# A change to a kernel

A Trainium2 kernel in raw Bass. Each change is traced through the code before it is run; then its result is given, and at the end why.

## The inputs

From the reference program:

~~~python
D_MODEL = 1024
BATCH = 1
SEQ = 512
DEPTH = 2
GRID_W = 64
CTX_LEN = 256
EPS = 1e-6
CONV_DIM = 512
CONV_WIDTH = 31
MLSTM_HEADS = 4
MLSTM_QK = 64
MLSTM_V = 128
MLSTM_CHUNK = 64
AB_SIZES = (CONV_DIM, CONV_DIM, MLSTM_HEADS * MLSTM_QK, MLSTM_HEADS * MLSTM_QK,
            MLSTM_HEADS * MLSTM_V, MLSTM_HEADS * MLSTM_V, 4 * MLSTM_HEADS)
AB_IN = sum(AB_SIZES)
AB_OUT = CONV_DIM + MLSTM_HEADS * MLSTM_V
MLA_HEADS = 16
MLA_Q_LORA = 512
MLA_KV_LORA = 256
MLA_NOPE = 64
MLA_ROPE = 32
MLA_V = 64
MLA_QK = MLA_NOPE + MLA_ROPE
MLA_IN = MLA_Q_LORA + MLA_KV_LORA + MLA_ROPE
ROPE_BASE = 10000.0
ATTN_BLOCK = 128
FFN_DIM = 2816
FFN_CONV_WIDTH = 3
DA_HEADS = 4
DA_HEAD_DIM = 64
DA_V_DIM = 2 * DA_HEAD_DIM
DA_QK = 2 * DA_HEADS * DA_HEAD_DIM
DA_WIDTH = DA_HEADS * DA_V_DIM
DIL_GROUPS = ((128, 1), (512, 4), (2048, 16))
DB_HEADS = 8
DB_HEAD_DIM = 64
DB_WIDTH = DB_HEADS * DB_HEAD_DIM
N_BRANCH = 2
FFN_HIDDEN = -(-8 * D_MODEL // (3 * 256)) * 256
Q_BLOCK = 128
def setup_inputs(seed=0):
    out = dict(first_inputs(seed))
    for name, value in second_inputs(seed + 1).items():
        if name != "x":
            out[name + "_2"] = value
    return out
def setup_inputs(seed=0):
    import zlib
    import numpy as np
    out = dict(_drawn_inputs(seed))
    spreads = {}
    factors = {'ab_ln_b': 4.162,
     'mla_q_norm': 8.0,
     'mla_q_gain': 8.0,
     'mla_k_gain': 8.0,
     'ffn_conv_b': 4.343}
    for name, (base, spread) in spreads.items():
        noise = np.random.default_rng([zlib.crc32(name.encode()), seed]).standard_normal(out[name].shape)
        drawn = base * np.exp(spread * noise) if base else spread * noise
        out[name] = jnp.asarray(drawn.astype(out[name].dtype))
    for name, factor in factors.items():
        out[name] = (out[name] * factor).astype(out[name].dtype)
    return out
~~~

## The kernel

This version passes the check below. Parts that the changes do not touch are left out, as marked.

~~~python
from contextlib import ExitStack
import concourse.bass as bass
import numpy as np
from concourse import mybir
F32 = mybir.dt.float32
F32R = mybir.dt.float32r
ACT = mybir.ActivationFunctionType
ALU = mybir.AluOpType
AX_X = mybir.AxisListType.X
P = 128
D = 1024
KD = D // P
T, C = 512, 256
TC = T + C
SLOTS = 3
# ... lines 16 to 60 left out
G_MLA = [_take(7), _take(3)]
# ... lines 62 to 94 left out
def program(nc, stream, ada, xT, cT, cond, lam, pcol, cmat, trope, brope, bmask, out):
    with ExitStack() as ctx:
# ... lines 97 to 118 left out
        with nc.sbuf_tensor("arena", [P, ARENA], F32) as arena:
# ... lines 120 to 127 left out
        bank = [pB[:, 0:512], pB[:, 512:1024], pB2[:, :]]
# ... lines 129 to 147 left out
        def col(name, i=0, parts=slice(0, P)):
            return pc[parts, _cols[name] + i:_cols[name] + i + 1]
# ... lines 150 to 165 left out
        chunk_done = sem("chunk_done")
        evac = [sem(f"evac{b}") for b in range(SLOTS)]
# ... lines 168 to 173 left out
        sq_ready, sq_used, rt_ready, rstd_ready = sem("sq_ready"), sem("sq_used"), sem("rt_ready"), sem("rstd_ready")
# ... lines 175 to 203 left out
        def pe_wait_chunk(pe, g):
            pe.wait_ge(lo_ready, v(g + 1))
            pe.wait_ge(evac[g % SLOTS], v(g // SLOTS + 1))
# ... lines 207 to 213 left out
        def wt(s, kt, c0=0, c1=P):
# ... lines 215 to 217 left out
        def rows(hi, lo, width, kt, c0, c1, base=0):
# ... lines 219 to 239 left out
        def act_hi_part(act, g):
            if not (isinstance(g, Lin) and g.a) and v(g) >= G_ALL:
                return
            s = g % SLOTS
            act.wait_ge(raw_full[s], v((g // SLOTS + 1) * 16))
            act.wait_ge(chunk_done, v(g + 1))
            act.activation(w_hi[:, s, :], w_raw[:, s, :], ACT.Copy).then_inc(hi_ready, 1)
        def done(g):
            return v(g + (1 + SLOTS))
        def ev(g):
            return evac[g % SLOTS], v(g // SLOTS + 2)
        H, B = (h_hi, h_lo), (b_hi, b_lo)
        XH, XB = (xh_hi, xh_lo), (xb_hi, xb_lo)
        ctx_bank = [pT[:, 0:C], pT[:, 512:512 + C], pO[:, 0:C]]
        def act_square(act, name, kt, src, n, ready=None):
            c = NORMS.index(name)
            base = N_BASE[c]
            if ready is not None:
                act.wait_ge(*ready)
            if base + kt >= 2:
                act.wait_ge(sq_used, base + kt - 1)
            act.activation(sq[:, kt % 2, 0:n], src(kt), ACT.Square).then_inc(sq_ready, 1)
# ... lines 262 to 303 left out
        def act_high(act, name, kt, n, width, shift, dst):
            act.wait_ge(nt_ready, N_BASE[NORMS.index(name)] + kt + 1)
            o = dst[2] + kt * width
            if shift is None:
                act.activation(dst[0][:, o:o + n], nt[:, kt % 3, 0:n], ACT.Copy).then_inc(nhi_ready, 1)
            else:
                act.activation(dst[0][:, o:o + n], nt[:, kt % 3, 0:n], ACT.Identity, bias=shift(kt)).then_inc(nhi_ready, 1)
# ... lines 311 to 346 left out
        def dve_norm(dve, name, src, n, width, gain, shift=None, dst=None):
            for kt in range(N_KT[NORMS.index(name)] + 1):
                dve_norm_tile(dve, name, kt, src, n, width, gain, shift, dst)
# ... lines 350 to 451 left out
        cq, ckv = view(0, 4, T), view(2048, 2, TC)
# ... lines 453 to 459 left out
        def pe_out(pe, g0, src, width, n, kts=KD, ready=None):
# ... lines 461 to 488 left out
        def act_out(act, g0, made=2):
            items(act, KD + 2 - made, SLOTS, lambda m: act_hi_part(act, m + (g0 + made)))
        def dve_residual(dve, g0, m, dst, n, layer, part, stream_):
            dve.wait_ge(chunk_done, done(m + g0))
            src = pO[:, :] if g0 in (G_MLAOUT, G_ABOUT[0]) and m == 0 else bank[(m + g0) % SLOTS][:, 0:n]
            dve.scalar_tensor_tensor(dst[:, m, :], src, modc(layer, part, m, stream_), dst[:, m, :],
                                     ALU.mult, ALU.add).then_inc(evac[(m + g0) % SLOTS], 1)
# ... lines 496 to 540 left out
        def act_joint_ffn(act):
            for p, (j0, nj) in enumerate(PIECES):
                g0 = g_piece(0, p)
                if p:
                    act.wait_ge(chunk_done, done(g0 - 1))
                def body(j, made=False):
# ... lines 547 to 550 left out
                    act.wait_ge(chunk_done, done(g))
                    act.wait_ge(conv_ready, v(j + 1))
                    act.activation(gpad[:, s, 1:1 + T], bank[g % SLOTS][:, 0:T], ACT.Copy)
                    act.activation(gpad_c[:, s, 1:1 + C], ctx_bank[g % SLOTS], ACT.Copy).then_inc(evac[g % SLOTS], 1)
# ... lines 555 to 558 left out
                    act.wait_ge(*ev(g + 1))
# ... lines 560 to 567 left out
        def dve_joint_ffn(dve):
            for p, (j0, nj) in enumerate(PIECES):
                g0 = g_piece(0, p)
                if p:
                    dve.wait_ge(chunk_done, done(g0 - 1))
                def body(j):
# ... lines 574 to 577 left out
                    dve.wait_ge(*ev(g))
# ... lines 579 to 587 left out
                    dve.wait_ge(chunk_done, done(g + 1))
                    dve.wait_ge(act_lo, v(j + 1))
                    dve.tensor_tensor(vbuf[:, s, :], bank[(g + 1) % SLOTS][:, 0:T], cl, ALU.mult)
                    dve.tensor_tensor(vbuf_c[:, s, :], ctx_bank[(g + 1) % SLOTS], cc, ALU.mult).then_inc(evac[(g + 1) % SLOTS], 1)
# ... lines 592 to 595 left out
                def out_body(m):
                    g = m + (g0 + 2 * nj)
                    dve.wait_ge(chunk_done, done(g))
# ... lines 599 to 601 left out
                    dve.scalar_tensor_tensor(cm_, ctx_bank[g % SLOTS], modd(0, 5, m, 1), cm_, ALU.mult, ALU.add
                                             ).then_inc(evac[g % SLOTS], 1)
# ... lines 604 to 640 left out
        def act_ffn(act, call, n, conv, post=None):
            for p, (j0, nj) in enumerate(PIECES):
                g0 = g_piece(call, p)
                if p:
                    act.wait_ge(chunk_done, done(g0 - 1))
                def body(j, made=False):
# ... lines 647 to 650 left out
                    if conv:
                        act.wait_ge(chunk_done, done(g))
                        act.wait_ge(conv_ready, v(j + (call * F_TILES + 1)))
                        act.activation(gpad[:, s, 1:1 + n], bank[g % SLOTS][:, 0:n], ACT.Copy).then_inc(evac[g % SLOTS], 1)
# ... lines 655 to 657 left out
                    else:
                        act.wait_ge(*ev(g))
                        act.activation(cbuf[:, s, 0:n], cbuf[:, s, 0:n], ACT.Silu).then_inc(gelu_ready, 1)
                        act_hi_part(act, g + 3)
                    act.wait_ge(*ev(g + 1))
# ... lines 663 to 673 left out
        def dve_ffn(dve, call, n, conv, layer, out_body, last_body, last_norm):
            for p, (j0, nj) in enumerate(PIECES):
                g0 = g_piece(call, p)
                if p:
                    dve.wait_ge(chunk_done, done(g0 - 1))
                def body(j):
# ... lines 680 to 682 left out
                    if conv:
                        w = [dcol("ffn_w", j + (layer * 3 + i) * F_TILES) for i in range(3)]
                        dve.wait_ge(*ev(g))
# ... lines 686 to 693 left out
                    else:
                        dve.wait_ge(chunk_done, done(g))
                        dve.wait_ge(act_lo, v(J + 1))
                        dve.tensor_tensor(cbuf[:, s, 0:n], bank[g % SLOTS][:, 0:n], rstd, ALU.mult).then_inc(evac[g % SLOTS], 1)
                        dve.wait_ge(gelu_ready, v(J + 1))
                    dve.wait_ge(chunk_done, done(g + 1))
                    dve.wait_ge(act_lo, v(J + 1))
                    dve.tensor_tensor(vbuf[:, s, 0:n], bank[(g + 1) % SLOTS][:, 0:n], cbuf[:, s, 0:n], ALU.mult).then_inc(evac[(g + 1) % SLOTS], 1)
# ... lines 702 to 711 left out
        def residual_body(dve, dst, n, layer, stream_):
            def body(p, g0, m):
                dve.wait_ge(chunk_done, done(m + g0))
                xm = dst[:, dyn(m, 1), :].rearrange("p a b -> p (a b)")
                dve.scalar_tensor_tensor(xm, bank[(m + g0) % SLOTS][:, 0:n], modd(layer, 5, m, stream_), xm,
                                         ALU.mult, ALU.add).then_inc(evac[(m + g0) % SLOTS], 1)
            return body
        f_whole = sem("f_whole")
        def f_body(dve, l):
            def body(p, g0, m):
                dve.wait_ge(chunk_done, done(m + g0))
                fm = f[:, dyn(m, 1), :].rearrange("p a b -> p (a b)")
                if p == 0:
                    dve.tensor_copy(fm, bank[(m + g0) % SLOTS][:, :]).then_inc(evac[(m + g0) % SLOTS], 1)
                elif p + 1 < len(PIECES):
                    dve.tensor_tensor(fm, bank[(m + g0) % SLOTS][:, :], fm, ALU.add).then_inc(evac[(m + g0) % SLOTS], 1)
                else:
                    dve.tensor_tensor(fm, bank[(m + g0) % SLOTS][:, :], fm, ALU.add).then_inc(f_whole, 1)
                    dve.wait_ge(f_whole, v(m + (l * KD + 1)))
                    dve.tensor_tensor(fm, fm, rstd, ALU.mult).then_inc(evac[(m + g0) % SLOTS], 1)
# ... lines 732 to 749 left out
        def pe_gates(pe, i):
            if i == 1:
                pe.wait_ge(*ev(G_QKVO[0]))
                pe.wait_ge(*ev(G_QKVO[1]))
# ... lines 754 to 851 left out
        def dve_taps(dve, s, a, b):
            w = NTOK[s]
            for n in range(a, b):
                pair, m = divmod(n, TAPS)
                k = TAP_ORDER[m]
                for e in range(2):
# ... lines 858 to 860 left out
                    if m == 0:
                        dve.wait_ge(*ev(G_GLU[s] + 2 * j + 1))
# ... lines 863 to 911 left out
        def dve_ln_scale(dve, s):
            c = NORMS.index(LN[s])
            dve.wait_ge(rstd_ready, c + 1)
            for kt in range(CT):
                dve.scalar_tensor_tensor(u_at(s)(kt), u_at(s)(kt), col("ln_g", kt), ln_rstd[s], ALU.mult, ALU.mult).then_inc(nt_ready, 1)
            for kt in range(CT):
                dve.wait_ge(nt_ready, N_BASE[c] + kt + 1)
                dve.tensor_scalar(u_at(s)(kt), u_at(s)(kt), col("ln_b", kt), None, ALU.add).then_inc(ln_affine, 1)
# ... lines 920 to 933 left out
        expo = [flat(attT)[:, i * TC:(i + 1) * TC] for i in range(2)] + [under[:, 0, 1024:1024 + TC]]
        hflat = [under[:, 2, 0:TC], hsum[:, :, :].rearrange("p a b -> p (a b)")]
# ... lines 936 to 1009 left out
        def pe_mlstm(pe):
            pe.wait_ge(padded, 1)
            pe.wait_ge(ncm_ready, 1)
            for i in range(10, 13):
                pe.wait_ge(*ev(G_QKVO[1] + i))
# ... lines 1015 to 1030 left out
        def pe_about_part(pe, e, kt):
            s = (G_ABOUT[0] + e) % SLOTS
            last = pe_three(pe, about_bank(e), [(wt(s, kt), rows(*H, T, kt, 0, T))], kt == 0, kt == KD - 1)
            if kt == KD - 1:
                last.then_inc(chunk_done, 1)
        def pe_about(pe):
# ... lines 1037 to 1052 left out
            for m in range(SLOTS, KD):
                pe_chunk(pe, g + m, H, T, T)
            pe_added_sums(pe, "ffn_lat", T)
        def act_bias_rows(act, q):
# ... lines 1057 to 1059 left out
            act.activation(nbig[q % 2], half_of("N", q)[:, 0:TC], ACT.Copy).then_inc(ml_nb, 1)
# ... lines 1061 to 1084 left out
        def act_head_high(act, h):
            act.wait_ge(hs_val, h + 1)
            o = CT + h
            act.activation(h_hi[:, o * T:o * T + T], hflat[h % 2][:, C:TC], ACT.Copy).then_inc(hs_hi, 1)
            act.activation(b_hi[:, o * C:o * C + C], hflat[h % 2][:, 0:C], ACT.Copy).then_inc(hs_hi, 1)
        def act_mlstm(act):
# ... lines 1091 to 1094 left out
            for m in range(STEPS):
# ... lines 1096 to 1107 left out
                if m == 7:
                    act_hi_part(act, G_ABOUT[0] + 2)
                if m == STEPS - 3:
                    act.wait_ge(mod_ready, n_ada // KD)
                    for kt in range(2):
                        act_ln_high(act, 0, kt, H, T)
            act.wait_ge(ml_pv, STEPS)
            for kt in range(2, CT):
                act_ln_high(act, 0, kt, H, T)
# ... lines 1117 to 1120 left out
            for kt in range(CT):
                act_ln_high(act, 1, kt, B, C)
# ... lines 1123 to 1139 left out
                last = dve.scalar_tensor_tensor(pk, half_of("S", m)[:, a * P:b * P], QK_M ** -0.5, pk, ALU.mult, ALU.mult)
# ... lines 1141 to 1166 left out
        def dve_head_value(dve, h):
            dve.wait_ge(hs_turned, h + 1)
            dve.scalar_tensor_tensor(hflat[h % 2], half_of("F", h)[:, 0:TC], col("head_gain", h), sig_o[:, h, :], ALU.mult, ALU.mult
                                     ).then_inc(hs_val, 1)
        def dve_head_low(dve, h):
            o = CT + h
            dve.wait_ge(hs_hi, 2 * h + 1)
            dve.tensor_tensor(h_lo[:, o * T:o * T + T], hflat[h % 2][:, C:TC], h_hi[:, o * T:o * T + T].bitcast(F32), ALU.subtract).then_inc(hs_lo, 1)
            dve.wait_ge(hs_hi, 2 * h + 2)
            dve.tensor_tensor(b_lo[:, o * C:o * C + C], hflat[h % 2][:, 0:C], b_hi[:, o * C:o * C + C].bitcast(F32), ALU.subtract).then_inc(hs_lo, 1)
        def dve_mlstm(dve, link):
            dve_bias_diag(dve, 0)
            for m in range(STEPS):
# ... lines 1180 to 1203 left out
                if m >= STEPS - 2:
                    dve_ln_low(dve, 0, m - (STEPS - 2), H, T)
            for kt in range(2, CT):
                dve_ln_low(dve, 0, kt, H, T)
# ... lines 1208 to 1212 left out
            for kt in range(CT):
                dve_ln_low(dve, 1, kt, B, C)
        SRC = ((H, T), (B, C))
        def pe_glu(pe, s, first=0):
            items(pe, 2 * CT - first, SLOTS, lambda m: pe_chunk(pe, m + G_GLU[s], *SRC[s], NTOK[s]), first)
        def pe_glu_first(pe):
            for e in range(2):
                pe_wait_chunk(pe, G_GLU[0] + e)
            for kt in range(KD):
# ... lines 1222 to 1224 left out
                for e in range(2):
                    last = pe_three(pe, bank[e][:, :], [(wt(e, kt), rows(*H, T, kt, 0, T))], kt == 0, kt == KD - 1)
# ... lines 1227 to 1229 left out
            pe_chunk(pe, G_GLU[0] + 2, H, T, T)
# ... lines 1231 to 1234 left out
        def pe_qkvo(pe, s):
            src, width = SRC[s]
            for i in range(13):
                pe_chunk(pe, G_QKVO[s] + i, src, width, NTOK[s])
                if 5 < i <= 9:
                    k = s * HEADS_M + i - 6
                    pe.wait_ge(*ev(G_QKVO[s] + i - 1))
# ... lines 1242 to 1255 left out
        def act_sigmoid(act, g):
            act.wait_ge(chunk_done, done(g))
            act.activation(sig_g[g // 2 % 3][:, 0:T], bank[g % SLOTS][:, 0:T], ACT.Sigmoid).then_inc(evac[g % SLOTS], 1)
        def act_glu_first(act):
            g = G_GLU[0]
            xct, ctx_ready = tile_of(xc, C), (ctx_in, 16)
            act.wait_ge(lam_sums, 2 * LAYERS)
            for kt in range(KD):
                act_high(act, "mix_lat", kt, T, T, lambda k: modc(0, 0, k, 0), (*H, 0))
                if kt < 4:
                    act_strip_square(act, "mix_ctx", kt, xct, C, ctx_ready)
            act_hi_part(act, g + 2)
            for kt in range(4, KD - 1):
                act_strip_square(act, "mix_ctx", kt, xct, C, ctx_ready)
            act_hi_part(act, g + 3)
# ... lines 1271 to 1273 left out
            act_hi_part(act, g + 4)
            act_sigmoid(act, g + 2)
            act_hi_part(act, g + 5)
            act_root(act, "mix_ctx", C)
            for kt in range(KD):
                act_high(act, "mix_ctx", kt, C, C, lambda k: modc(0, 0, k, 1), (*B, 0))
        def act_glu(act, s, first=0):
            n = NTOK[s]
            for j in range(first, CT):
                g = G_GLU[s] + 2 * j
                act_hi_part(act, g + 2)
                act.wait_ge(chunk_done, done(g))
                if s * CT + j >= 3:
                    gp = g - 6 if j >= 3 else G_GLU[0] + 2 * (CT + j - 3)
                    act.wait_ge(*ev(gp + 1))
                act.activation(sig_g[(s * CT + j) % 3][:, 0:n], bank[g % SLOTS][:, 0:n], ACT.Sigmoid).then_inc(evac[g % SLOTS], 1)
                act_hi_part(act, g + 3)
        def dve_glu(dve, s, first=0, last=CT):
            n = NTOK[s]
            for j in range(first, last):
# ... lines 1294 to 1298 left out
                dve.wait_ge(*ev(g))
                dve.wait_ge(chunk_done, done(g + 1))
                dve.tensor_tensor(up[s][:, j, PADW:PADW + n], bank[(g + 1) % SLOTS][:, 0:n], sig_g[(s * CT + j) % 3][:, 0:n], ALU.mult
                                  ).then_inc(evac[(g + 1) % SLOTS], 1)
        def act_qkvo(act, s):
            n, c0 = NTOK[s], SEQ0[s]
            for i in range(13):
                g = G_QKVO[s] + i
                act_hi_part(act, g + 2)
                act.wait_ge(chunk_done, done(g))
                b = bank[g % SLOTS][:, 0:n]
                if i == 0:
                    act.activation(grow[:, c0:c0 + n], b[0:40, :], ACT.Identity, bias=col("gate_row", 0, slice(0, 40))).then_inc(evac[g % SLOTS], 1)
                elif i < 5:
                    act.activation((qm if i < 3 else km)[:, (i - 1) % 2, c0:c0 + n], b, ACT.Copy).then_inc(evac[g % SLOTS], 1)
                elif i < 9:
                    if s * HEADS_M + i >= 7:
                        act.wait_ge(vm_turned, s * HEADS_M + i - 6)
                    act.activation(vfeat[(i - 5) % 2][:, 0:n], b, ACT.Copy).then_inc(evac[g % SLOTS], 1)
                else:
                    act.activation(sig_o[:, i - 9, c0:c0 + n], b, ACT.Sigmoid).then_inc(evac[g % SLOTS], 1)
# ... lines 1320 to 1338 left out
        knope, krope = view(4608, TC), hsum[:, :, :].rearrange("p a b -> p (a b)")
        k_wide = view(7424, 4, TC)
# ... lines 1341 to 1344 left out
        k_rstd = flat(attA)[:, 0:TC]
        PART = (slice(0, C), slice(C, TC))
# ... lines 1347 to 1352 left out
        def o_place(p):
            return B if p < PAIRS_A // 2 else H
# ... lines 1355 to 1366 left out
        kr_sq, kr_step, max_ready, scores_seen = sem("kr_sq"), sem("kr_step"), sem("max_ready"), sem("scores_seen")
# ... lines 1368 to 1416 left out
        def pe_chunk_used(pe, g):
            pe.sem_inc(chunk_done, 1)
            if g < G_MLAOUT - SLOTS or g % SLOTS != 2:
                pe.sem_inc(evac[g % SLOTS], 1)
        def pe_turn(pe, turn):
# ... lines 1422 to 1432 left out
            elif what == "K":
                g = g_keys(n)
                pe_wait_chunk(pe, g)
                pe_three(pe, dst, [(wt(g % SLOTS, n % 2 * 2 + kt), rows(h_hi, h_lo, TC, kt, C, TC)) for kt in range(2)]).then_inc(k_proj, 1)
            elif what == "C":
                g = g_keys(n)
                pe_three(pe, dst[:, 0:C], [(wt(g % SLOTS, n % 2 * 2 + kt), rows(h_hi, h_lo, TC, kt, 0, C)) for kt in range(2)]).then_inc(k_proj, 1)
            elif what == "V":
                g = g_keys(2 * (n // 3))
                wv = [tuple(w_[:, g % SLOTS, 512 + kt * 256:768 + kt * 256] for w_ in (w_hi, w_lo)) for kt in range(2)]
                for t in (n % 3 * 2, n % 3 * 2 + 1):
                    last = pe_three(pe, dst[:, t % 2 * 256:t % 2 * 256 + 256],
                                    [(rows(h_hi, h_lo, TC, kt, t * P, (t + 1) * P), wv[kt]) for kt in range(2)])
# ... lines 1446 to 1448 left out
                r = ROPE_A[0][0]
                part = dst if n else dst[:, 0:C]
                pe.matmul(part, ones[r, :], rope_sum[n][r, :], start=True, stop=True).then_inc(rope_summed, 1)
            elif what == "SQ":
                pe.wait_ge(q_sq, 2 * n + 2)
                for e in range(2):
                    rows_of = (const("upto")[:, QK_A - 1:QK_A], const("from")[:, ROPE:ROPE + 1])[e]
                    for t in range(TB):
# ... lines 1457 to 1463 stand in the diff
                pe.wait_ge(k_total, 2 * n + 2)
                pe.matmul(dst[:, 0:C], by_pair, hsq_k[0], start=True, stop=True).then_inc(k_sum, 1)
            elif what == "AV":
                pe.wait_ge(a_ca, 8 * n + 8)
                pe.wait_ge(a_cd, 8 * n + 8)
                pe.wait_ge(va_copied, 3 * (n // 2) + 3)
                for kt in range(6):
                    for e in range(2):
# ... lines 1472 to 1483 left out
        def pe_unit_scores(pe, u):
# ... lines 1485 to 1492 left out
            for a, b in ((0, 512), (512, TC)):
# ... lines 1494 to 1516 left out
        def pe_mla_heads(pe):
            for turn in FIRST_TURNS:
                if turn == ("Q", 0):
                    pe.wait_ge(*ev(G_MLA[1] + 1))
                    pe.wait_ge(nlo_ready, norm_done("cq"))
                if turn == ("Q", 1):
                    pe_norm(pe, "ckv_ctx", C)
                if turn == ("K", 0):
                    pe.wait_ge(nlo_ready, norm_done("ckv_lat"))
                if turn == ("C", 0):
                    pe.wait_ge(nlo_ready, norm_done("ckv_ctx"))
# ... lines 1528 to 1553 left out
        def act_unit_exp(act, u):
# ... lines 1555 to 1559 left out
            act.activation(attP[:, u % 2, :], score[u % 2][:, 0:TC], ACT.Exp, bias=anm[:, u % 4:u % 4 + 1], scale=q_col(u),
# ... lines 1561 to 1566 left out
        def act_turn(act, turn):
# ... lines 1568 to 1570 left out
            if what == "Q":
# ... lines 1572 to 1576 left out
                act.activation(qraw[n % 2][r, :], src[r, :], ACT.Copy, scale=col("q_gain", n % 2, r))
                act.activation(hsq_q[n % 2], src, ACT.Square).then_inc(q_sq, 1)
            elif what == "K":
# ... lines 1580 to 1582 left out
                act.activation(knope[:, C:TC], src, ACT.Copy, scale=col("k_gain"))
                act.activation(hsq_k[1], src, ACT.Square).then_inc(k_sq, 1)
            elif what == "C":
                act.wait_ge(k_proj, 2 * n + 2)
                act.activation(knope[:, 0:C], src[:, 0:C], ACT.Copy, scale=col("k_gain"))
# ... lines 1588 to 1596 left out
            elif what == "SK":
                act.wait_ge(k_sum, 2 * n + 1)
                act.wait_ge(k_scaled, 2 * n)
                act.activation(k_rstd[:, C:TC], src, ACT.Ln, **w).then_inc(k_ln, 1)
# ... lines 1601 to 1617 left out
        def act_rope_squares(act, part, ready):
            r = ROPE_A[0][0]
            act.wait_ge(*ready)
            act.activation(rope_sum[part][r, :], krope[r, PART[part]], ACT.Square).then_inc(kr_sq, 1)
# ... lines 1622 to 1628 left out
            r = ROWS_A[n % 2]
            act.wait_ge(k_scaled, n + 1)
            act.activation(mla_k[r, n % 2, :], k_wide[r, 2 + n % 2, :], ACT.Copy).then_inc(k_high, 1)
        def act_mla_heads(act):
            for turn in FIRST_TURNS:
                act_turn(act, turn)
                if turn == ("Q", 0):
                    act_root(act, "ckv_ctx", C)
# ... lines 1637 to 1643 stand in the diff
                if turn == ("SQ", 0):
                    act_key_high(act, 0)
            act_unit_exp(act, 0)
            act_unit_exp(act, 1)
            act_key_high(act, 1)
            act_hi_part(act, G_HEADS + 3)
            for p in range(PAIRS_A):
                n, g = 2 * p + 2, G_HEADS + 3 * (p // 2)
                for s, beside in enumerate(turns_beside(p)):
# ... lines 1653 to 1662 left out
                    if p + 1 < PAIRS_A:
# ... lines 1664 to 1667 left out
                        if p % 2 and s == 4:
                            act_hi_part(act, g + 6)
                        if p % 2 == 0 and s in (4, 6):
                            act_hi_part(act, g + (4 if s == 4 else 5))
# ... lines 1672 to 1675 left out
        def dve_unit_max(dve, u):
            p = u % 4
            dve.wait_ge(a_s, u + 1)
            dve.tensor_reduce(amx[:, p:p + 1], score[u % 2][:, 0:TC], AX_X, ALU.max).then_inc(max_ready, 1)
# ... lines 1680 to 1687 left out
        def dve_query_turn(dve, n):
# ... lines 1689 to 1694 left out
            dve.scalar_tensor_tensor(mt1[r, :], src[r2, :], col("q_gain", b, r2), sinm[r2, :], ALU.mult, ALU.mult)
            dve.scalar_tensor_tensor(qraw[b][r, :], src[r, :], col("q_gain", b, r), cosm[r, :], ALU.mult, ALU.mult).then_inc(q_step, 1)
# ... lines 1697 to 1705 left out
        def dve_key_scale(dve, n):
# ... lines 1707 to 1712 left out
            dve.wait_ge(kr_step, 7)
# ... lines 1714 to 1736 left out
            dve.tensor_tensor(o_place(p)[1][:, o], o_row, o_place(p)[0][:, o].bitcast(F32), ALU.subtract).then_inc(o_lo, 1)
        def dve_mla_const(dve):
            dve.memset(by_pair[0:64, 0:64], 1.0)
            dve.memset(by_pair[0:64, 64:P], 0.0)
            dve.memset(by_pair[64:P, 0:64], 0.0)
            dve.memset(by_pair[64:P, 64:P], 1.0).then_inc(kr_step, 1)
        def dve_rope_keys(dve):
            r, r2, kr = slice(NOPE, QK_A), slice(QK_A, P), krope
# ... lines 1745 to 1754 stand in the diff
            dve.wait_ge(kr_sq, 2)
            dve.tensor_scalar(kr[r, 0:C], kr[r, 0:C], col("k_gain", 1, r), None, ALU.mult).then_inc(kr_step, 1)
            dve.wait_ge(kr_step, 5)
            dve.tensor_copy(kr[0:ROPE, :], kr[r, :])
            dve.tensor_copy(kr[QK_A:P, :], kr[r, :]).then_inc(kr_step, 1)
            dve.wait_ge(kr_step, 6)
# ... lines 1761 to 1770 stand in the diff
            dve_key_scale(dve, 0)
            dve_key_scale(dve, 1)
            dve_key_low(dve, 0)
            dve_query_turn(dve, 2)
            dve_unit_max(dve, 0)
            dve_unit_max(dve, 1)
            dve_key_low(dve, 1)
            dve_query_rope(dve, 2)
            for p in range(PAIRS_A):
# ... lines 1780 to 1782 left out
                if p + 1 == PAIRS_A:
                    dve.wait_ge(av_scaled, PAIRS_A - 1)
                    dve.sem_inc(evac[2], 1)
# ... lines 1786 to 1814 left out
        def pe_mla_in(pe):
            lat, ctx_ = G_MLA
            chunk = lambda j: pe_chunk(pe, lat + j, H, T, T)
            ctx_chunk = lambda j: pe_chunk(pe, ctx_ + j, B, C, C)
            pe_first_chunks(pe, lat, 2, normed("mla_lat"), H, T, T)
            pe_strip_sums(pe, "mla_ctx", 0, 4, C)
            chunk(2)
            pe_strip_sums(pe, "mla_ctx", 4, KD - 1, C)
            chunk(3)
            pe_strip_end(pe, "mla_ctx", C)
            chunk(4)
            chunk(5)
            for kt in range(2):
                pe_square_sum(pe, "cq", kt, T)
            chunk(6)
# ... lines 1830 to 1838 stand in the diff
            places += [ckv[:, j, 0:C] for j in range(2)] + [krope[r, 0:C]]
            g0 = G_MLA[0]
            def evacuate(j):
                g = g0 + j
                n = T if j < 7 else C
                rows_ = r if j in (6, 9) else slice(0, P)
                if j:
                    act_hi_part(act, g + 2)
                act.wait_ge(chunk_done, done(g))
                act.activation(places[j], bank[g % SLOTS][rows_, 0:n], ACT.Copy).then_inc(evac[g % SLOTS], 1)
            def highs(name, width, shift, dst):
                for kt in range(N_KT[NORMS.index(name)]):
                    act_high(act, name, kt, C if "ctx" in name else T, width, shift, dst)
            ctx_in = ev(g_ffn_end(0))
            act.preload_act_table_set(LN_EXP)
            for kt in range(4):
                act_strip_square(act, "mla_ctx", kt, tile_of(xc, C), C, ctx_in)
            evacuate(0)
            evacuate(1)
            for kt in range(4, KD - 1):
                act_strip_square(act, "mla_ctx", kt, tile_of(xc, C), C, ctx_in)
            evacuate(2)
            act_strip_part(act, "mla_ctx", C)
            act_strip_square(act, "mla_ctx", KD - 1, tile_of(xc, C), C, ctx_in)
            evacuate(3)
            act_hi_part(act, g0 + 6)
            act_root(act, "mla_ctx", C)
            highs("mla_ctx", C, lambda kt: modc(1, 0, kt, 1), (*B, 0))
            act.wait_ge(chunk_done, done(g0 + 4))
            act.activation(places[4], bank[(g0 + 4) % SLOTS][:, 0:T], ACT.Copy).then_inc(evac[(g0 + 4) % SLOTS], 1)
            for kt in range(2):
                act_square(act, "cq", kt, tile_of(cq), T)
            evacuate(5)
# ... lines 1872 to 1889 stand in the diff
                dve.wait_ge(chunk_done, done(g0 + m))
                if m >= 3:
                    dve.wait_ge(perm_b, m - 2)
                dve.scalar_tensor_tensor(nt[:, m % 3, :], bank[(g0 + m) % SLOTS][:, 0:T], modc(1, 5, m, 0), x[:, m, :], ALU.mult, ALU.add
                                         ).then_inc(evac[(g0 + m) % SLOTS], 1)
            return body
        def act_permute(act, g0):
            act.preload_act_table_set(LN_EXP)
            for m in range(KD):
                act_hi_part(act, g0 + 2 + m)
                if m == KD - 1:
                    act_hi_part(act, g0 + KD + 2)
                act.wait_ge(*ev(g0 + m))
                act.activation(x[:, m, :].rearrange("p (q j t) -> p q j t", q=TB, j=4),
                               nt[:, m % 3, :].rearrange("p (q t j) -> p q j t", q=TB, j=4), ACT.Copy).then_inc(perm_b, 1)
                act_added_square(act, "mixpre0", m, tile_of(x), T, (perm_b, m + 1))
# ... lines 1906 to 1963 left out
        def pe_products(pe, l, a, b):
            for pos in range(a, b):
# ... lines 1966 to 1970 left out
                (wh, wl), (hh, hl) = wt(s, kt), rows(*H, T, kt, 0, T)
# ... lines 1972 to 2027 left out
        def pe_weighted(pe, l, u, t):
            n, par = (l * TURNS + u) * TB + t, u % 2
            first, cnt = turn_chunks(u)
            if t == 0:
                for k in range(first + 2 * cnt // 3, first + cnt):
                    pe.wait_ge(*ev(G_DIFF[l] + k))
# ... lines 2034 to 2066 left out
        def pe_pairs(pe, l):
            g = G_DIFF[l]
            pe_first_chunks(pe, g, 2, normed(f"mixpre{l}"), H, T, T)
# ... lines 2070 to 2090 left out
        def act_chunk(act, l, k):
            g = G_DIFF[l] + k
            s = g % SLOTS
            act.wait_ge(chunk_done, done(g))
            if values_in([k]) and l * N_VS + V_NO[k]:
                act.wait_ge(v_turned, l * N_VS + V_NO[k])
            if k >= PAIR_CHUNKS:
                act.activation(sg[k - PAIR_CHUNKS], bank[s][:, :], ACT.Copy).then_inc(evac[s], 1)
# ... lines 2099 to 2117 left out
            act_hi_part(act, g + SLOTS)
        def act_values(act, l, k):
# ... lines 2120 to 2124 left out
            act.activation(vt[u % 2][:, kind(k)[1], :, :], bank[s][:, :].rearrange("p (a b) -> p a b", b=P), ACT.Copy).then_inc(evac[s], 1)
# ... lines 2126 to 2195 left out
        def dve_rope(dve, link, l, k):
# ... lines 2197 to 2203 left out
            dve.tensor_tensor(to, bank[s][:, :], cos2, ALU.mult).then_inc(evac[s], 1)
            dve.tensor_tensor(qsw[r % 2], qsw[r % 2], sin2, ALU.mult).then_inc(rope_step, 1)
            dve.wait_ge(rope_step, r + 1)
            dve.wait_ge(*ev(G_DIFF[l] + k))
# ... lines 2208 to 2262 left out
        def dve_value(dve, l, u):
            dve.wait_ge(o_turned, KD + l * TURNS + u + 1)
            if diff(u):
                dve.tensor_scalar(of, pO[:, :], col("subln", l), 1.0 - lambda_init(l), ALU.mult, ALU.mult).then_inc(o_val, 1)
# ... lines 2267 to 2320 left out
        def pe_merge(pe, l):
            pe.wait_ge(o_lo, KD + (l + 1) * TURNS)
            for m in range(KD):
# ... lines 2324 to 2326 left out
                pe_three(pe, bank[s][:, :], [(wt(s, kt), rows(*B, T, kt, 0, T)) for kt in range(4)])
                pe_three(pe, second(m), [(wt(s, kt), rows(*B, T, kt, 0, T)) for kt in range(4, 8)]).then_inc(chunk_done, 1)
                if m + 2 < KD:
                    for c in range(2):
                        pe_chunk(pe, g_gate(l, m + 2) + c, H, T, T)
# ... lines 2332 to 2334 left out
        def act_merge(act, l):
            for k in range(EARLY):
                act.wait_ge(*ev(G_MERGE[l] + k))
                act.activation(sg[k], sg[k], ACT.Sigmoid).then_inc(gates_ready, 1)
            for m in range(KD - 2):
                act.wait_ge(chunk_done, done(g_both(l, m)))
                act_hi_part(act, g_both(l, m) + SLOTS)
                for c in range(2):
                    g = g_gate(l, m + 2) + c
                    act.wait_ge(chunk_done, done(g))
                    act.wait_ge(*ev(g_both(l, m)))
                    act.activation(sg[m % 2 * 2 + c], bank[g % SLOTS][:, :], ACT.Sigmoid).then_inc(evac[g % SLOTS], 1)
                    act_hi_part(act, g + SLOTS)
            for m in range(KD):
                if m >= KD - 2:
                    act.wait_ge(chunk_done, done(g_both(l, m)))
                    act_hi_part(act, g_both(l, m) + SLOTS)
# ... lines 2352 to 2356 left out
        def dve_merge(dve, l):
            for m in range(KD):
                g = g_both(l, m)
                s = g % SLOTS
                dve.wait_ge(chunk_done, done(g))
# ... lines 2362 to 2365 left out
                else:
                    dve.wait_ge(*ev(g_gate(l, m) + 1))
                dve.tensor_tensor(tm[:, 0, :], bank[s][:, :], sg[m % 2 * 2], ALU.mult)
                dve.tensor_tensor(tm[:, 1, :], second(m), sg[m % 2 * 2 + 1], ALU.mult).then_inc(evac[s], 1)
                dve.wait_ge(*ev(g))
# ... lines 2371 to 2379 left out
        def dve_wout(dve, l):
            def body(m):
                dve.wait_ge(chunk_done, done(m + G_OUT[l]))
                dve.tensor_copy(f[:, dyn(m, 1), :].rearrange("p a b -> p (a b)"), bank[(m + G_OUT[l]) % SLOTS][:, :]).then_inc(evac[(m + G_OUT[l]) % SLOTS], 1)
# ... lines 2384 to 2386 left out
        def dve_post(dve, name, l, gain, before):
            c = NORMS.index(name)
            dve.wait_ge(rstd_ready, c + 1)
            for kt in range(KD + 1):
                if kt < KD:
                    if kt >= 3:
                        dve.wait_ge(x_ready, before * KD + kt - 2)
                    dve.scalar_tensor_tensor(nt[:, kt % 3, :], f[:, kt, :], col(gain, l * KD + kt), rstd, ALU.mult, ALU.mult
# ... lines 2395 to 2399 left out
        def dve_post_split(dve, l):
# ... lines 2401 to 2403 left out
            for kt in range(KD + 2):
                if kt < KD:
                    if kt >= 3:
                        dve.wait_ge(x_ready, 2 * l * KD + kt - 2)
                    dve.scalar_tensor_tensor(nt[:, kt % 3, :], f[:, kt, :], col("mix_post", l * KD + kt), rstd, ALU.mult, ALU.mult
# ... lines 2409 to 2413 left out
                if kt >= 2:
# ... lines 2415 to 2417 left out
                    dve.scalar_tensor_tensor(h_lo[:, o], x[:, k, :], col("ffn_pre", l * KD + k), h_hi[:, o].bitcast(F32),
                                             ALU.mult, ALU.subtract).then_inc(nlo_ready, 1)
        def act_scaled(act, l):
            name = f"ffnpre{l}"
            act.preload_act_table_set(LN_EXP)
            act.wait_ge(chunk_done, done(G_OUT[l] + KD - 1))
            for kt in range(KD):
                act.wait_ge(x_ready, 2 * l * KD + kt + 1)
                act.activation(h_hi[:, kt * T:kt * T + T], x[:, kt, :], ACT.Identity, scale=col("ffn_pre", l * KD + kt)).then_inc(nhi_ready, 1)
                if kt == KD - 1:
                    act_strip_part(act, name, T)
                act_strip_square(act, name, kt, tile_of(x), T, (x_ready, 2 * l * KD + kt + 1))
            act_root(act, name, T)
        def tile_of(t_, n=T):
            return lambda kt: t_[:, kt, 0:n]
        def gains(name, l):
            return lambda kt: col(name, l * KD + kt)
# ... lines 2435 to 2437 left out
        def _(sp):
# ... lines 2439 to 2452 left out
            sp.wait_ge(chunk_done, done(G_QKVO[0] + 12))
# ... lines 2454 to 2505 left out
        def _(pe):
# ... lines 2507 to 2521 left out
            pe_out_sums(pe, G_ABOUT[1], B, C, C, KD, None, "ffn_ctx")
# ... lines 2523 to 2527 left out
            for l in range(LAYERS):
# ... lines 2529 to 2532 left out
                pe_out_sums(pe, G_OUT[l], H, T, T, KD, lambda kt: (m_lo, l * KD + kt + 1), f"mixpost{l}")
                pe_ffn(pe, 2 + l, f"ffnpre{l}", T, T, f"ffnpost{l}")
        @block.scalar
        def _(act):
# ... lines 2537 to 2539 left out
            act_hi_part(act, 0)
            act_hi_part(act, 1)
            xt, xct = tile_of(x), tile_of(xc, C)
# ... lines 2543 to 2551 left out
            for m in range(KD):
                if m:
                    act_hi_part(act, G_ABOUT[1] + 2 + m)
                act_high(act, "ffn_lat", m, T, T, lambda kt: modc(0, 3, kt, 0), (*H, 0))
                if m == KD - 1:
                    act_strip_part(act, "ffn_ctx", C)
                act_strip_square(act, "ffn_ctx", m, xct, C, ev(G_ABOUT[1] + m))
            act_hi_part(act, G_FFN[0] + 2)
# ... lines 2560 to 2564 left out
            act_norm(act, "mla_lat", xt, T, T, None, lambda kt: modc(1, 0, kt, 0), (*H, 0), done(g_ffn_end(0)), squares=False)
# ... lines 2566 to 2571 left out
            act_norm(act, "mla_ffn", xt, T, T, None, lambda kt: modc(1, 3, kt, 0), (*H, 0),
                     done(G_MLAOUT + KD - 1), squares=False)
# ... lines 2574 to 2577 left out
            ft = tile_of(f)
            for l in range(LAYERS):
                act_norm(act, f"mixpre{l}", xt, T, T, None, None, (*H, 0), done(G_DIFF[l] - 1),
# ... lines 2581 to 2589 left out
        def _(dve):
            for b in range(SLOTS):
                dve.sem_inc(evac[b], 1)
# ... lines 2593 to 2609 left out
            xt, xct = tile_of(x), tile_of(xc, C)
# ... lines 2611 to 2616 left out
            dve_norm(dve, "mix_lat", xt, T, T, mods(0, 1, 0), mods(0, 0, 0), (*H, 0))
            dve_glu(dve, 0, 0, 1)
            dve_norm(dve, "mix_ctx", xct, C, C, mods(0, 1, 1), mods(0, 0, 1), (*B, 0))
# ... lines 2620 to 2626 left out
            for m in range(KD + 1):
                dve_norm_tile(dve, "ffn_lat", m, xt, T, T, mods(0, 4, 0), mods(0, 3, 0), (*H, 0))
                if m < KD:
                    dve_residual(dve, G_ABOUT[1], m, xc, C, 0, 2, 1)
            dve_norm(dve, "ffn_ctx", xct, C, C, mods(0, 4, 1), mods(0, 3, 1), (*XH, 0))
            dve.memset(gpad_c[:, :, 0:1], 0.0)
            dve.memset(gpad_c[:, :, C + 1:C + 2], 0.0)
            pad_gates(T, 2)
            dve_joint_ffn(dve)
# ... lines 2636 to 2644 stand in the diff
            dve_norm(dve, "mla_ffn", xt, T, T, mods(1, 4, 0), mods(1, 3, 0), (*H, 0))
            pad_gates(T, 3)
            dve_ffn(dve, 1, T, True, 1, residual_body(dve, x, T, 1, 0), permuted_body(dve), "mixpre0")
            dve.wait_ge(lam_exp, 1)
            for l in range(LAYERS):
                nl = neg_lam[:, l:l + 1]
                link(dve, dve.tensor_tensor(nl, lam_s[:, 2 * l + 1:2 * l + 2], lam_s[:, 2 * l:2 * l + 1], ALU.subtract))
                link(dve, dve.tensor_scalar(nl, nl, lambda_init(l), None, ALU.subtract))
            dve.wait_ge(rope_in, 32 + 48)
            for l in range(LAYERS):
                dve_norm(dve, f"mixpre{l}", xt, T, T, gains("mix_pre", l), None, (*H, 0))
# ... lines 2656 to 2732 left out
def feature_columns(a):
# ... lines 2734 to 2740 left out
    for n, k in (("conv_b", "ab_conv_b"), ("ln_g", "ab_ln_g"), ("ln_b", "ab_ln_b"), ("head_gain", "ab_head_gain"),
                 ("q_norm", "mla_q_norm"), ("kv_norm", "mla_kv_norm")):
# ... lines 2743 to 2816 left out
~~~

## The check

Each version is built for the chip and then run in the instruction-level simulator with its race detector on. The run must end, and the outputs must be finite and agree with the reference within bounds. A version can fail by a data race, a semaphore race, a deadlock, NaN or inf, wrong values, a read of memory that it has not written, or a refusal by the build. The simulator fills memory that was never written with NaN and refuses most reads of bytes that still belong to an earlier tile.

## Change 1, to the kernel above

~~~diff
--- before.py
+++ after.py
@@ -1457,7 +1457,7 @@
                         last = pe.matmul(dst[:, e * TB + t:e * TB + t + 1], hsq_q[e][:, t * P:(t + 1) * P], rows_of, start=True, stop=True)
                 last.then_inc(q_sum, 1)
             elif what == "SK":
-                pe.wait_ge(kr_step, 4)
+                pe.wait_ge(kr_step, 1)
                 pe.wait_ge(k_total, 2 * n + 1)
                 pe.matmul(dst, by_pair, hsq_k[1], start=True, stop=True).then_inc(k_sum, 1)
             elif what == "SC":
@@ -1637,7 +1637,6 @@
                 if turn == ("Q", 1):
                     for kt in range(2):
                         act_high(act, "ckv_ctx", kt, C, TC, None, (*H, 0))
-                    act_rope_squares(act, 0, ev(G_MLA[1] + 2))
                 if turn == ("C", 0):
                     act_query_high(act, 0)
                     act_query_high(act, 1)
@@ -1745,10 +1744,10 @@
             gain = col("k_gain", 1, slice(NOPE, P))
             dve.wait_ge(kr_sq, 1)
             dve.tensor_scalar(kr[NOPE:P, C:TC], kr[NOPE:P, C:TC], gain, None, ALU.mult).then_inc(kr_step, 1)
-            dve.wait_ge(kr_step, 1)
+            dve.wait_ge(kr_step, 2)
             dve.tensor_tensor(mt1[r, :], kr[r2, C:TC], sinm[r2, :], ALU.mult)
             dve.tensor_tensor(kr[r, C:TC], kr[r, C:TC], cosm[r, :], ALU.mult).then_inc(kr_step, 1)
-            dve.wait_ge(kr_step, 2)
+            dve.wait_ge(kr_step, 3)
             dve.tensor_tensor(kr[r, C:TC], kr[r, C:TC], mt1[r, :], ALU.add).then_inc(kr_step, 1)
         def dve_rope_context(dve):
             r, kr = slice(NOPE, QK_A), krope
@@ -1761,10 +1760,11 @@
             dve.memset(kr[r, :], 0.0).then_inc(kr_step, 1)
         def dve_mla_heads(dve):
             dve_query_turn(dve, 0)
+            dve_norm(dve, "ckv_ctx", tile_of(ckv, C), C, TC, lambda kt: col("kv_norm", kt), None, (*H, 0))
             dve_query_rope(dve, 0)
             dve_query_turn(dve, 1)
             dve_query_rope(dve, 1)
-            dve_norm(dve, "ckv_ctx", tile_of(ckv, C), C, TC, lambda kt: col("kv_norm", kt), None, (*H, 0))
+            dve_rope_keys(dve)
             dve_rope_context(dve)
             dve_query_low(dve, 0)
             dve_query_low(dve, 1)
@@ -1830,9 +1830,10 @@
             for kt in range(2, 4):
                 pe_square_sum(pe, "cq", kt, T)
             pe.wait_ge(nlo_ready, norm_done("mla_ctx"))
-            for j in range(3):
-                ctx_chunk(j)
+            ctx_chunk(0)
+            ctx_chunk(1)
             pe_norm(pe, "ckv_lat", T)
+            ctx_chunk(2)
         def act_mla_in(act):
             r = slice(NOPE, P)
             places = [cq[:, j, :] for j in range(4)] + [ckv[:, j, C:TC] for j in range(2)] + [krope[r, C:TC]]
@@ -1872,18 +1873,26 @@
             for kt in range(2, 4):
                 act_square(act, "cq", kt, tile_of(cq), T)
             evacuate(6)
+            act_hi_part(act, g0 + 9)
             act_rope_squares(act, 1, ev(g0 + 6))
             act_root(act, "cq", T)
-            highs("cq", T, None, (*B, KD * C))
-            evacuate(7)
             for kt in range(2):
                 act_square(act, "ckv_lat", kt, lambda k: ckv[:, k, C:TC], T)
-            evacuate(8)
-            evacuate(9)
+            for kt in range(4):
+                act_high(act, "cq", kt, T, T, None, (*B, KD * C))
+                if kt == 1:
+                    act_hi_part(act, g0 + 10)
             act_root(act, "ckv_lat", T)
+            for j in (7, 8):
+                act.wait_ge(chunk_done, done(g0 + j))
+                act.activation(places[j], bank[(g0 + j) % SLOTS][:, 0:C], ACT.Copy).then_inc(evac[(g0 + j) % SLOTS], 1)
             for kt in range(2):
-                act_square(act, "ckv_ctx", kt, tile_of(ckv, C), C)
+                act_square(act, "ckv_ctx", kt, lambda k: ckv[:, k, 0:C], C)
             highs("ckv_lat", TC, None, (*H, C))
+            act_hi_part(act, g0 + 11)
+            act.wait_ge(chunk_done, done(g0 + 9))
+            act.activation(places[9], bank[(g0 + 9) % SLOTS][r, 0:C], ACT.Copy).then_inc(evac[(g0 + 9) % SLOTS], 1)
+            act_rope_squares(act, 0, ev(g0 + 9))
             act_hi_part(act, G_HEADS + 2)
         def permuted_body(dve):
             def body(g0, m):
@@ -2636,9 +2645,8 @@
             dve_norm(dve, "mla_lat", xt, T, T, mods(1, 1, 0), mods(1, 0, 0), (*H, 0))
             dve_norm(dve, "mla_ctx", xct, C, C, mods(1, 1, 1), mods(1, 0, 1), (*B, 0))
             dve_norm(dve, "cq", tile_of(cq), T, T, lambda kt: col("q_norm", kt), None, (*B, KD * C))
+            dve_mla_const(dve)
             dve.wait_ge(rope_in, 32)
-            dve_rope_keys(dve)
-            dve_mla_const(dve)
             dve_norm(dve, "ckv_lat", lambda kt: ckv[:, kt, C:TC], T, TC, lambda kt: col("kv_norm", kt), None, (*H, C))
             dve_mla_heads(dve)
             dve_out_residual(dve, G_MLAOUT, x, T, 1, 2, 0, "mla_ffn")
~~~

### Trace

1. The hunks in order.
- (a) PE turn "SK": the wait on `kr_step` goes from 4 to 1.
- (b) `act_mla_heads`: `act_rope_squares(act, 0, ev(G_MLA[1] + 2))` leaves turn ("Q", 1).
- (c) `dve_rope_keys`: its own waits on `kr_step` go 1→2 and 2→3.
- (d) `dve_mla_heads`: the "ckv_ctx" norm moves between `dve_query_turn(dve, 0)` and `dve_query_rope(dve, 0)`; `dve_rope_keys` moves to before `dve_rope_context`.
- (e) `pe_mla_in`: `ctx_chunk(2)` moves after `pe_norm(pe, "ckv_lat", T)`.
- (f) `act_mla_in`: the weight high parts, the "ckv_lat" squares, the cq highs, the evacuations of chunks 7 to 9, the "ckv_ctx" squares and rope squares 0 are reordered. It touches `ckv`, `krope`, `sq`, `evac`, `hi_ready` and `kr_sq`.
- (g) DVE main: `dve_mla_const` goes before the wait on `rope_in`, and `dve_rope_keys` goes away there.

2. Hunks (a), (c), (g): is the `kr_step` numbering whole? The last memset of `dve_mla_const` makes 1. `dve_rope_keys` then makes 2 (scale), waits 2, makes 3 (cos product), waits 3, makes 4 (add). `dve_rope_context` makes 5 after the context scale, and its printed `dve.wait_ge(kr_step, 5)` agrees; the copies make 6, the memset 7, and `dve_key_scale` waits 7. All increments are on DVE in this order. "SK" reads `by_pair`, written by increment 1, so a wait for 1 covers its operand.

3. Could `by_pair` now be written too early? Before, the constants followed `kr_sq` ≥ 1. Now they follow the cq norm on DVE, whose low parts consume the ACT highs of cq. Those highs follow `act_rope_squares(act, 1, ...)` on ACT, so the constants still come after that point. Where `by_pair` lies in memory is left out.

4. Hunk (b) with the end of (f): `G_MLA = [_take(7), _take(3)]`, so with consecutive takes `G_MLA[1] + 2` is g0+9. The new call waits on `ev(g0 + 9)`, the same condition. `kr_sq` still becomes 1 for part 1 and 2 for part 0. `dve_rope_context` waits 2 before scaling `kr[r, 0:C]`, so the square reads unscaled data. The first trip of DVE over `kr[NOPE:P, C:TC]` waits `kr_sq` ≥ 1, so the latent half is guarded too.

5. Weight high parts in (f): does each chunk still get one, in order? `evacuate(1)` to `evacuate(3)` make g0+3 to g0+5, then g0+6 explicitly, `evacuate(5)` makes g0+7, `evacuate(6)` makes g0+8. Now g0+9, g0+10, g0+11 and `G_HEADS + 2` (= g0+12) follow. The old evacuations 7, 8, 9 made the same three. `act_hi_part(g)` waits `chunk_done` ≥ v(g+1), which is done(g-3): g0+9 needs chunk 6, already evacuated; g0+10 needs chunk 7; g0+11 needs chunk 8; g0+12 needs chunk 9. The count is intact.

6. Can (e) against (f) deadlock? `ctx_chunk(0)` needs the lo part of g0+7 and the evacuation of chunk 4, both from before; `ctx_chunk(1)` needs g0+8 and evacuation 5. Neither waits for new ACT work. `pe_norm` of "ckv_lat" needs its squares, which ACT issues after `act_root(act, "cq", T)` and before the cq highs. ACT at `act_hi_part(act, g0 + 10)` waits for chunk 7, which precedes `pe_norm` on PE. `act_root(act, "ckv_lat", T)` needs the sums, which PE can give. `ctx_chunk(2)` needs g0+9, made right after `evacuate(6)`, and evacuation 6. No cycle appears there.

7. Hunk (d): the DVE norm "ckv_ctx" needs `rstd_ready` from `act_root(act, "ckv_ctx", C)`, after ACT turn ("Q", 0), and then the highs after ACT turn ("Q", 1). Does ACT turn ("Q", 1) need `dve_query_rope(dve, 0)`? The waits of that turn are left out (1572 to 1576), so this is not settled. `mt1` stays live across the norm from `dve_query_turn(dve, 0)` to `dve_query_rope(dve, 0)`; where it lies is left out. `dve_rope_keys` reuses `mt1[r, :]` only after `dve_query_rope(dve, 1)`.

8. Same-engine reads in (f): does ACT read what ACT has just written? First case: squares of "ckv_lat" read `ckv[:, k, C:TC]`, written by evacuations 4 and 5. Between stand `evacuate(6)` and `act_rope_squares(act, 1, ev(g0 + 6))`, whose wait is met only by the later evacuation 6 on ACT. `ev(g0 + 6)` names `evac[(g0+6) % 3]`, reached only when evacuation 6 completes. The ACT queue is strict FIFO by the Trainium skill's tensor-engine page, and both earlier copies precede it, so this read is covered.

9. Second case: the "ckv_ctx" squares. The new sequence is, for j = 7 then 8, `act.activation(places[j], ..., ACT.Copy).then_inc(evac[(g0 + j) % SLOTS], 1)`, with `places[7] = ckv[:, 0, 0:C]` and `places[8] = ckv[:, 1, 0:C]`. Directly after come `act_square(act, "ckv_ctx", kt, lambda k: ckv[:, k, 0:C], C)` for kt = 0 and 1. So square 0 reads what copy 7 wrote, with only copy 8 between; square 1 reads copy 8's output, with only square 0 between.

10. Does any wait in that stretch cover it? `act_square` is printed whole: `ready` is None here, so `act.wait_ge(*ready)` is not issued. The other wait is `act.wait_ge(sq_used, base + kt - 1)`, that is base-1 and base. PE raises `sq_used` for squares of earlier norms, up to the "ckv_lat" pair, issued on ACT before copies 7 and 8. It says nothing of these copies. The wait before copy 8, `chunk_done` ≥ done(g0+8), comes from `ctx_chunk(1)`, which waits on evacuation 5, not 7. Hence no wait on ACT is met by copy 7 or copy 8 before the squares read.

11. What did the old order have? Evacuations 7, 8, 9, then `act_root(act, "ckv_ctx"`'s predecessor `act_root(act, "ckv_lat", T)`, then the squares. The root is a two-stage step with semaphores `rt_ready` and `rstd_ready`; its body is left out, but it stood between the copies and the reads. The change moves the root ahead of both copies.

12. Is program order on ACT enough? The Trainium skill's Vector page states that a same-engine read-after-write without a semaphore can see stale data, and gives a ScalarE example: its accumulator output used as the next op's `scale` is read stale. FIFO start is not completion. The kernel itself waits on its own ACT copies elsewhere: `act_merge` has `act.wait_ge(*ev(G_MERGE[l] + k))` before reading `sg[k]`, `act_permute` passes `(perm_b, m + 1)`, and `act_rope_squares` takes `ev(g0 + 9)` for copy 9 a few lines below. The `ckv` read has no such wait. This is an unordered write and read of SBUF.

13. Remaining place: the "ckv_lat" highs write H from column C, whose last "mla_lat" reader is chunk 6, already awaited; context chunks read B. `rstd` is rewritten by the "ckv_lat" root only after the cq highs, hence after the cq scaling that they wait for. Both hold.

14. Weighing: counts, weight slots and rope numbering hold. The hidden waits of step 7 leave a possible hang, but later and only possible. The missing wait between the copies of chunks 7 and 8 and the "ckv_ctx" squares stands on every schedule and comes earlier. The forecast is a data race on `ckv[:, 0:2, 0:C]`.

Verdict before the run: it fails with a data race (chance of passing: 10 in 100).

### Result

The version failed with a data race.

~~~text
RaceCondition: Single-core race (core 0)
READ(arena) without proper synchronization with prior op WRITE(arena) which is Activation instruction #620, but this READ is only synchronized with Activation instructions through #618.
Prior Instruction I-18026 : ACT Activation wait:S[chunk_done]>=137 out=[dt.float32@arena_set+2048:[[13300, 128], [1, 256]]] in=[dt.float32@pB_set+512:[[1024, 128], [1, 256]], 0, 1, 0] func=ActivationFunctionType.Copy  update:S[evac1]++1
Current Instruction I-18030 : ACT Activation wait:S[sq_used]>=61 out=[dt.float32@attT_set:[[1536, 128], [1, 256]]] in=[dt.float32@arena_set+2048:[[13300, 128], [1, 256]], 0, 1, 0] func=ActivationFunctionType.Square  update:S[sq_ready]++1
~~~

## Trying a fix

Steps 9 and 10 found it. Prior write #620 is copy 7, from `bank[1]` into `arena` column 2048 (`ckv[:, 0, 0:C]`), raising `evac1`. Square I-18030 waits only `sq_used` ≥ 61, covering #618. Square 1 has the same slip with copy 8.

~~~diff
--- before.py
+++ after.py
@@ -1888,5 +1888,5 @@
                 act.activation(places[j], bank[(g0 + j) % SLOTS][:, 0:C], ACT.Copy).then_inc(evac[(g0 + j) % SLOTS], 1)
             for kt in range(2):
-                act_square(act, "ckv_ctx", kt, lambda k: ckv[:, k, 0:C], C)
+                act_square(act, "ckv_ctx", kt, lambda k: ckv[:, k, 0:C], C, ev(g0 + 7 + kt))
             highs("ckv_lat", TC, None, (*H, C))
             act_hi_part(act, g0 + 11)
~~~

Each square now waits for the `evac` count that its own copy raises, so both reads follow completed writes. The copies are issued earlier on ACT, so the waits cannot deadlock, and no count changes. What remains is whatever the race hid: the left-out waits of turn ("Q", 1), the place of `mt1` across the moved norm, and the places of `by_pair` and `rope_sum`. A pass is likelier than not. Chance of passing: 70 in 100.

The patched version passed the check.

The check now passes, so the two `ev` waits cure the fault; the patched version was not run on a chip. Each square waits for its own copy, so the order added is what the read needs. Square 0 gives up starting while copy 7 is unfinished; the change's reordering stays. One wait for copy 8 before both squares would also serve. The try ties #618 to the wrong wait. By the numbering of step 10, `sq_used` ≥ 61 reaches only the first "ckv_lat" square, and the second one, four cq highs, a weight high part and the root stand between it and copy 7. The message's #618 takes in every earlier wait on ACT; a left-out wait in `act_root` likely supplies it. The forecast's doubts rested on left-out lines. No hunk was tested alone.

## Why change 1 failed

The message shows the rule: ACT program order does not order a read after a write; an explicit drain is needed, or a wait that can be met only once that write or a later ACT compute instruction has completed, directly or through another engine. Before the change, the "ckv_lat" squares stood between copies 7 and 8, so by the numbering of step 10 the wait of square 0 on `sq_used` was itself met only after copy 7. `act_root(act, "ckv_lat", T)` stood after both copies; likely its left-out wait covered copy 8. Chip harm is unclear: the Vector page measures same-engine stale reads, but one intervening DVE op removes them, and here one ACT instruction intervenes.

The trace in hindsight. Steps 9 and 10 decided it, and they hold. Step 3 (place of `by_pair`), step 7 (waits of turn ("Q", 1), place of `mt1`) and step 11 (body of `act_root`) rested on left-out lines. Step 11 also leaves out the "ckv_lat" squares that stood between evacuations 7 and 8, which the change moved ahead of copy 7 as well. The pass of the patched version settles, for the simulator, the possible hang of step 7 and both placement doubts. The message does not name the second pair of step 9, copy 8 into square 1; the patched version guards it too, through kt = 1.

To carry over. When a reorder moves instructions out from between a ScalarE or VectorE write and the same engine's read of the same bytes, check that an explicit drain stands between them, or that a wait before the read can still be met only once that write, or a later compute instruction of that engine, has completed. The wait may be met directly or through another engine's count.
